# A change to a kernel

A Trainium2 kernel in raw Bass. Each change is traced through the code before it is run; then its result is given, and at the end why.

## The inputs

From the reference program:

~~~python
D_MODEL = 1024
BATCH = 1
SEQ = 512
DEPTH = 1
HEAD_DIM = 64
N_HEADS_SB = 8
N_HEADS_FOX = 8
D_SB = N_HEADS_SB * HEAD_DIM
D_FOX = N_HEADS_FOX * HEAD_DIM
D_MIX = D_SB + D_FOX
D_IN = 3 * D_SB + 3 * D_FOX + N_HEADS_FOX
D_FF = 2816
D_PLE = 256
BLOCK_Q = 128
EPS = 1e-6
FFN_RES_WEIGHT = 0.5
FORGET_BIAS_INIT = 3.0
kernel_name = "hybrid_stickbreak_fox_macaron_block"
_drawn_inputs = setup_inputs
def setup_inputs(seed: int = 0) -> dict:
    key = jax.random.key(seed)
    ks = iter(jax.random.split(key, 32))
    def dense(shape, fan_in):
        return jax.random.normal(next(ks), (DEPTH,) + shape, jnp.float32) * (fan_in ** -0.5)
    def gain(dim):
        return 1.0 + 0.02 * jax.random.normal(next(ks), (DEPTH, dim), jnp.float32)
    inp = {}
    inp["x"] = jax.random.normal(next(ks), (BATCH, SEQ, D_MODEL), jnp.float32)
    inp["p"] = jax.random.normal(next(ks), (DEPTH, BATCH, SEQ, D_PLE), jnp.float32)
    inp["ffn1_pre_g"] = gain(D_MODEL)
    inp["ffn1_w_gate"] = dense((D_MODEL, D_FF), D_MODEL)
    inp["ffn1_w_up"] = dense((D_MODEL, D_FF), D_MODEL)
    inp["ffn1_w_down"] = dense((D_FF, D_MODEL), D_FF)
    inp["ffn1_post_g"] = gain(D_MODEL)
    inp["mix_pre_g"] = gain(D_MODEL)
    inp["w_in"] = dense((D_MODEL, D_IN), D_MODEL)
    inp["b_forget"] = FORGET_BIAS_INIT + 0.5 * jax.random.normal(next(ks), (DEPTH, N_HEADS_FOX), jnp.float32)
    inp["sb_group_g"] = gain(D_SB)
    inp["fox_group_g"] = gain(D_FOX)
    inp["w_out"] = dense((D_MIX, D_MODEL), D_MIX)
    inp["mix_post_g"] = gain(D_MODEL)
    inp["ffn2_pre_g"] = gain(D_MODEL)
    inp["ffn2_w_gate"] = dense((D_MODEL, D_FF), D_MODEL)
    inp["ffn2_w_up"] = dense((D_MODEL, D_FF), D_MODEL)
    inp["ffn2_w_down"] = dense((D_FF, D_MODEL), D_FF)
    inp["ffn2_post_g"] = gain(D_MODEL)
    inp["ple_pre_g"] = gain(D_MODEL)
    inp["w_ple_gate"] = dense((D_MODEL, D_MODEL), D_MODEL)
    inp["w_ple_proj"] = dense((D_PLE, D_MODEL), D_PLE)
    inp["ple_post_g"] = gain(D_MODEL)
    return inp
def setup_inputs(seed=0):
    import zlib
    import numpy as np
    out = dict(_drawn_inputs(seed))
    spreads = {}
    factors = {'ffn1_pre_g': 3.938,
     'ffn1_post_g': 5.565,
     'mix_pre_g': 3.333,
     'sb_group_g': 23.919,
     'fox_group_g': 24.442,
     'mix_post_g': 12.32,
     'ffn2_pre_g': 24.019,
     'ffn2_post_g': 37.685,
     'ple_pre_g': 33.9,
     'ple_post_g': 24.111}
    for name, (base, spread) in spreads.items():
        noise = np.random.default_rng([zlib.crc32(name.encode()), seed]).standard_normal(out[name].shape)
        drawn = base * np.exp(spread * noise) if base else spread * noise
        out[name] = __import__('jax').numpy.asarray(drawn.astype(out[name].dtype))
    for name, factor in factors.items():
        out[name] = (out[name] * factor).astype(out[name].dtype)
    return out
~~~

## The kernel

This version passes the check below. Parts that the changes do not touch are left out, as marked.

~~~python
import concourse.bass as bass
from concourse import mybir
from contextlib import ExitStack
P = 128
SEQ = 512
D = 1024
DC = D // P
FF = 2816
FC = FF // P
HEADS = 8
HD = 64
TILES = HEADS // 2
# ... lines 13 to 26 left out
PLAIN = 3
UP_UNITS = PLAIN * STEP_UNITS
FAST = STEPS - PLAIN
# ... lines 30 to 69 left out
Z_AT = {0: (0, 0, 512), 3: (1, 0, 128), 1: (1, 128, 384), 2: (2, 0, 256)}
Z_BANKS = [[0], [3, 1], [2]]
Z_W = [512, 512, 256]
Z_COLS = sum(Z_W)
# ... lines 74 to 79 left out
L_AT = {3: (0, 0, 512), 2: (1, 0, 384), 0: (1, 384, 128), 1: (2, 0, 256)}
# ... lines 81 to 87 left out
X_PIECE = [i for i, (first, end) in enumerate(X_PIECES) for _ in range(first, end)]
# ... lines 89 to 102 left out
def build(nc, t, out):
# ... lines 104 to 108 left out
    with ExitStack() as ctx:
# ... lines 110 to 130 left out
        ones = sb("ones", [P, P])
# ... lines 132 to 143 left out
        def over_rows(first, count):
            return over[:, first - ALIAS_ROW:first - ALIAS_ROW + count, :]
# ... lines 146 to 195 left out
        bank = [ctx.enter_context(nc.psum_tensor(f"bank{i}", [P, SEQ], f32)) for i in range(8)]
        Z, O_BANK, G_BANK, L_BANKS, T_BANK = bank[0:3], bank[3], bank[4], [bank[5], bank[6]], bank[7]
# ... lines 198 to 209 left out
        gate_out, up_out, silu_done, h_f, hid_hi, hid_lo = map(sem, (
            "gate_out", "up_out", "silu_done", "h_full", "hid_hi", "hid_lo"))
        x_sum, xc_hi, xc_lo = sem("x_sum"), sem("xc_hi"), sem("xc_lo")
        block_loaded = [[sem(f"block_loaded{i}_{j}") for j in range(4)] for i in range(2)]
# ... lines 214 to 224 left out
        z_done, absz, exp_z, lnz, sp_full, sp_hi, sp_lo, tri_done, a_exp, a_hi, a_lo = map(sem, (
            "z_done", "absz", "exp_z", "lnz", "sp_full", "sp_hi", "sp_lo", "tri_done", "a_exp", "a_hi", "a_lo"))
# ... lines 227 to 245 left out
        def _(sp):
# ... lines 247 to 252 left out
            def load_unit(u, slot, src, k, size=4 * P):
                if not isinstance(u, int) or u >= SLOTS:
                    sp.wait_ge(w_lo, u - SLOTS + 1)
                dst = w_raw[:, slot, 0:size].rearrange("p (k n) -> p k n", k=k)
                sp.dma_start(dst, src).then_inc(raw_loaded[slot], 16)
            def load_fast(f, q, w):
                par = q % 2
                done = BLOCKS * (FAST * f + q - 2)
                for i, (kind, half) in enumerate(((0, 0), (1, 0), (1, 1), (0, 1))):
# ... lines 262 to 270 left out
                    c = slice(256 * (PLAIN + q), 256 * (PLAIN + q) + 256)
# ... lines 272 to 412 left out
        def _(pool):
# ... lines 414 to 417 left out
            pool.memset(ones[:, :], 1.0).then_inc(consts, 1)
# ... lines 419 to 458 left out
        def _(act):
# ... lines 460 to 481 left out
            def factor(n, slot, s_bank, count, half=0, c=slice(0, SEQ)):
                act.wait_ge(summed, SUM_AT[n] + half + 1)
                act.activation(rms[:, slot, c], s_bank[:, c], ACT.Ln, bias=eps_col[:, :], scale=1.0 / count).then_inc(ln_done, 1)
                act.wait_ge(ln_done, SUM_AT[n] + half + 1)
                act.activation(rms[:, slot, c], rms[:, slot, c], ACT.Exp, scale=-0.5).then_inc(rms_ready, 1)
            def factor_halves(n, banks):
                for h, c in enumerate(HALVES):
                    factor(n, 0, banks[h], D, h, c)
            def prep(stage, n, gain, used, between=None):
                g = GAIN_AT[gain]
                if used:
                    act.wait_ge(w_used, used)
                for i, k in enumerate(ORDER[stage]):
                    for h, c in enumerate(HALVES if i == 0 else (slice(0, SEQ),)):
                        act.wait_ge(x_ready, updated(stage, 0) - 1 + h if i == 0 else updated(stage, i))
                        act.activation(xg[:, 0, k, c], xT[:, k, c], ACT.Copy, scale=gains[:, g + k:g + k + 1]).then_inc(xg_hi, 1)
                    squares(n, i, xT[:, k, :])
                    if between:
                        between(i)
            def block_split_hi(f, q, k):
                n = BLOCKS * q + k
                before = ring_before(n)
                place = RING[n % len(RING)]
                if before is None:
                    act.wait_ge(w_used, U_UP[f] + RING_FREE[place])
                else:
                    act.wait_ge(block_used, BLOCKS * FAST * f + before + 1)
                if k in BLOCK_SUM:
                    act.wait_ge(block_sum, 4 * (FAST * f + q) + BLOCK_SUM[k])
                else:
                    act.wait_ge(block_loaded[q % 2][BLOCK_RAW[k]], 16 * (FAST // 2 * f + q // 2 + 1))
                act.activation(ring[0][place], raw_set[q % 2][BLOCK_RAW[k]], ACT.Copy).then_inc(block_hi, 1)
            def x_hi(f, j):
                act.wait_ge(x_sum, 12 * f + X_SUM[j])
                act.activation(xc[0][j], x_src[j], ACT.Copy).then_inc(xc_hi, 1)
            def hid_split_hi(f, s, slot):
                act.activation(hid[slot][0], hidden_f[:, ds(2 * s, 2), :], ACT.Copy).then_inc(hid_hi, 1)
            def up(f, pre_bank):
                n = N_FFN1_PRE if f == 0 else N_FFN2_PRE
                def split(u):
                    split_hi(U_UP[f] + u, u % SLOTS, after=U_UP[f] + u - SLOTS + 1)
                def hidden(s):
                    for a in range(2):
                        act.wait_ge(gate_out, 2 * (PLAIN * f + s) + a + 1)
                        act.activation(plain_tmp[a], plain_tmp[a], ACT.Silu).then_inc(silu_done, 1)
                if f == 0:
                    split(10)
                    factor(n, 0, pre_bank, D)
                    split(11)
                    hidden(0)
                    for u in range(12, 20):
                        split(u)
                        for j in {13: (0,), 16: (1,), 17: (2, 3), 18: (4, 5), 19: (6,)}.get(u, ()):
                            x_hi(f, j)
                    hidden(1)
                    split(20)
                    split(21)
                else:
                    split(12)
                    factor(n, 0, pre_bank, D)
                    split(13)
# ... lines 543 to 556 stand in the diff
                split(23)
                block_split_hi(f, 0, K_T1)
                block_split_hi(f, 0, K_T2)
                for q in range(FAST):
                    par, at = q % 2, FAST * f + q
                    last = q == FAST - 1
                    used = BLOCKS * at
                    block_split_hi(f, q, K_T3)
                    if q == 0:
                        hidden(2)
                    else:
                        act.wait_ge(gate2_done, at)
                        act.activation(sil[1 - par][:, 1, :], sil[1 - par][:, 1, :], ACT.Silu).then_inc(silu2_done, 1)
                    block_split_hi(f, q, K_G2)
                    act.wait_ge(block_used, used + K_G1 + 1)
                    if q >= 2:
                        act.wait_ge(fast_h, at - 1)
                    elif q == 1:
                        act.wait_ge(h_f, 2 * PLAIN * (f + 1))
                    act.activation(sil[par][:, 0, :], bank[4 * (1 - par)][:, :], ACT.Copy).then_inc(g1_copied, 1)
                    block_split_hi(f, q, K_T4)
                    block_split_hi(f, q, K_U2)
                    if not last:
                        block_split_hi(f, q + 1, K_G1)
                        block_split_hi(f, q + 1, K_T1)
                    else:
                        act.wait_ge(block_lo, BLOCKS * (FAST * f + FAST - 1))
                        act.wait_ge(h_f, 2 * PLAIN * f + 2)
                        hid_split_hi(f, 0, 0)
                        for i in range(2):
                            act.wait_ge(block_used, used + K_T3 + 1)
                            split_hi(U_DOWN[f] + i, i)
                    act.wait_ge(u_done, at + 1)
                    act.wait_ge(block_used, used + K_G2 + 1)
                    act.activation(sil[par][:, 0, :], bank[4 * (1 - par)][:, :], ACT.Silu).then_inc(silu1_done, 1)
                    if not last:
                        block_split_hi(f, q + 1, K_T2)
                act.wait_ge(gate2_done, FAST * (f + 1))
                act.activation(sil[1][:, 1, :], sil[1][:, 1, :], ACT.Silu).then_inc(silu2_done, 1)
                act.wait_ge(block_used, BLOCKS * FAST * (f + 1))
                for i in range(2, 4):
                    split_hi(U_DOWN[f] + i, i)
            def e_copy(r):
                act.wait_ge(e_done, r + 1)
                half, b = divmod(r, TB)
                act.activation(e_tok[TB * half + b], bank[PROJ_BANK[r]][:, :], ACT.Copy).then_inc(e_copied, 1)
            def split_ple(i, slot, used):
                act.wait_ge(w_used, used)
                act.wait_ge(ple_loaded[slot], 8 * (i - slot) + 16)
                act.activation(ple_row(0, i), ple_raw[slot].unsqueeze(1), ACT.Copy).then_inc(ple_hi, 1)
            def down(f):
                n = N_FFN1_POST if f == 0 else N_FFN2_POST
                base = U_DOWN[f] + 4 * BODY_STEPS
                act.preload_act_table_set("natural_log_exp_and_others")
                def step(s, slot):
                    act.wait_ge(w_used, U_DOWN[f] + 4 * s)
# ... lines 613 to 669 left out
            def softplus(hd):
                for b in range(3):
                    e = el[:, 512 * b:512 * b + Z_W[b]]
                    act.wait_ge(z_done, 3 * hd + b + 1)
                    act.activation(e, Z[b][:, 0:Z_W[b]], ACT.Abs).then_inc(absz, 1)
# ... lines 675 to 678 left out
                for b in range(3):
                    c = slice(512 * b, 512 * b + Z_W[b])
                    act.wait_ge(sp_full, 3 * hd + b + 1)
# ... lines 682 to 712 left out
            def mixer_tile(j, more):
                for hh in range(2):
# ... lines 715 to 722 left out
                    def unit(x):
                        if more:
# ... lines 725 to 734 left out
                    if hh == 0:
                        v_split(j, 0)
                        v_split(j, 1)
                        if not more:
# ... lines 739 to 741 left out
                    if hh == 1 and more:
# ... lines 743 to 745 left out
                    for b in range(3):
                        c = slice(512 * b, 512 * b + Z_W[b])
                        act.activation(el[:, c], Z[b][:, 0:Z_W[b]], ACT.Exp).then_inc(a_exp, 1)
# ... lines 749 to 751 left out
                    if hh == 0 and more:
                        unit(0)
                        unit(1)
                    if hh == 1 and not more:
# ... lines 756 to 758 left out
                    if hh == 1 and more:
# ... lines 760 to 773 left out
                    for b in range(3):
                        c = slice(512 * b, 512 * b + Z_W[b])
                        act.wait_ge(pt_done, 3 * hd + b + 1)
                        act.activation(pt_r[0][:, c], PT_BANKS[b][:, 0:Z_W[b]],
# ... lines 778 to 783 left out
                    else:
                        if more:
# ... lines 786 to 788 left out
                        if not more:
# ... lines 790 to 793 left out
                        if more:
# ... lines 795 to 909 left out
        def _(dve):
# ... lines 911 to 974 left out
                def between(k):
                    if k >= 2:
                        ahead(base, 0, stride, k - 2)
                return between
            def block_split_lo(f, q, k):
                n = BLOCKS * q + k
                place = RING[n % len(RING)]
                dve.wait_ge(block_hi, BLOCKS * FAST * f + n + 1)
                dve.tensor_tensor(ring[1][place], raw_set[q % 2][BLOCK_RAW[k]], plain(ring[0][place]), SUB).then_inc(block_lo, 1)
            def add_block(f, q, into, other, loaded):
                raw = raw_set[q % 2]
                dve.wait_ge(block_loaded[q % 2][loaded], 16 * (FAST // 2 * f + q // 2 + 1))
                dve.tensor_tensor(raw[into], raw[into], raw[other], ADD).then_inc(block_sum, 1)
            def make_t1(f, q):
                dve.wait_ge(block_lo, BLOCKS * (FAST * f + q) + K_G1 + 1)
                add_block(f, q, RAW_G1, RAW_U1, RAW_U1)
            def make_t3(f, q):
                dve.wait_ge(block_sum, 4 * (FAST * f + q) + SUM_T1)
                add_block(f, q, RAW_U1, RAW_U2, RAW_U2)
            def make_t2(f, q):
                dve.wait_ge(block_lo, BLOCKS * (FAST * f + q) + K_T1 + 1)
                add_block(f, q, RAW_G1, RAW_U2, RAW_U2)
            def make_t4(f, q):
                dve.wait_ge(block_lo, BLOCKS * (FAST * f + q) + K_G2 + 1)
                add_block(f, q, RAW_G1, RAW_G2, RAW_G2)
            def x_part(f, i):
                at = 12 * f
                if i < DC:
                    g = GAIN_AT[("ffn1_pre_g", "ffn2_pre_g")[f]]
                    dve.scalar_tensor_tensor(xn[:, i, :], xT[:, i, :], gains[:, g + i:g + i + 1], rms[:, 0, :],
                                             MUL, MUL).then_inc(x_sum, 1)
                elif i == DC:
                    dve.wait_ge(x_sum, at + DC)
                    dve.tensor_tensor(xs[K_T1], xn[:, 4:8, TOK[1]], xn[:, 0:4, TOK[1]], SUB).then_inc(x_sum, 1)
                elif i == DC + 1:
                    dve.tensor_tensor(xs[K_T3], xn[:, 0:4, TOK[0]], xn[:, 0:4, TOK[1]], SUB).then_inc(x_sum, 1)
                elif i == DC + 2:
                    dve.wait_ge(x_sum, at + DC + 1)
                    dve.tensor_tensor(xs[K_T2], xs[K_T1], xn[:, 0:4, TOK[0]], ADD).then_inc(x_sum, 1)
                elif i == DC + 3:
                    dve.wait_ge(x_sum, at + DC + 3)
                    dve.tensor_tensor(xs[K_U2], xs[K_T2], xn[:, 4:8, TOK[0]], SUB).then_inc(x_sum, 1)
                else:
                    j = i - DC - 4
                    dve.wait_ge(xc_hi, BLOCKS * f + j + 1)
                    dve.tensor_tensor(xc[1][j], x_src[j], plain(xc[0][j]), SUB).then_inc(xc_lo, 1)
            def hid_split_lo(f, s, slot):
                dve.wait_ge(hid_hi, STEPS * f + 1 + s)
                dve.tensor_tensor(hid[slot][1], hidden_f[:, ds(2 * s, 2), :], plain(hid[slot][0]), SUB).then_inc(hid_lo, 1)
            def up(f):
                n = N_FFN1_PRE if f == 0 else N_FFN2_PRE
                def split(u):
                    lo_of(U_UP[f] + u + 1, u % SLOTS)
                def plain_out(s):
                    banks = bank[4 * (s % 2):4 * (s % 2) + 4]
                    done = U_UP[f] + STEP_UNITS + STEP_UNITS * s
                    if s == 0 and f == 1:
                        done += 4
                    dve.wait_ge(w_used, done)
                    for a in range(2):
                        dve.tensor_tensor(plain_tmp[a], banks[a][:, :], rms[:, 0, :], MUL).then_inc(gate_out, 1)
                    for a in range(2):
                        dve.scalar_tensor_tensor(plain_tmp[2 + a], banks[2 + a][:, :], -1.0, rms[:, 0, :], MUL, MUL)\
                           .then_inc(up_out, 1)
                    for a in range(2):
                        at = 2 * (PLAIN * f + s) + a + 1
                        dve.wait_ge(silu_done, at)
                        dve.wait_ge(up_out, at)
                        dve.tensor_tensor(hidden_f[:, 2 * s + a, :], plain_tmp[a], plain_tmp[2 + a], MUL).then_inc(h_f, 1)
                if f == 0:
                    split(10)
                    split(11)
                    dve.wait_ge(rms_ready, SUM_AT[n] + 1)
                    dve.wait_ge(const_hi, 1)
                    x_part(f, 0)
                    x_part(f, 1)
                    plain_out(0)
                    for u in range(12, 20):
                        split(u)
                        for i in range(2):
                            x_part(f, 2 * (u - 11) + i)
                    plain_out(1)
                    split(20)
                    x_part(f, 18)
                    split(21)
                else:
                    for u in range(12, 16):
# ... lines 1062 to 1077 stand in the diff
                block_split_lo(f, 0, K_G1)
                make_t1(f, 0)
                split(22)
                make_t3(f, 0)
                split(23)
                block_split_lo(f, 0, K_T1)
                make_t2(f, 0)
                block_split_lo(f, 0, K_T2)
                def tokens(ap):
                    return ap.rearrange("p t (a n) -> p t a n", a=2)
                def up1(q):
                    at, banks = FAST * f + q, bank[4 * (1 - q % 2):4 * (1 - q % 2) + 4]
                    dve.wait_ge(block_used, BLOCKS * at + K_U2 + 1)
                    dve.wait_ge(gate2_done, at + 1)
                    u = nup[q % 2][:, 0, :]
                    dve.tensor_tensor(u, banks[1][:, :], u, ADD).then_inc(up1_done, 1)
                def fast_hidden(q):
                    at = FAST * f + q
                    dve.wait_ge(silu1_done, at + 1)
                    dve.wait_ge(silu2_done, at + 1)
                    dve.wait_ge(up1_done, at + 1)
                    s = PLAIN + q
                    out = hidden_f[:, 2 * s:2 * s + 2, :].rearrange("p a (t n) -> p t a n", t=2)
                    dve.tensor_tensor(out, tokens(sil[q % 2]), tokens(nup[q % 2]), MUL).then_inc(fast_h, 1)
                for q in range(FAST):
                    at, banks = FAST * f + q, bank[4 * (1 - q % 2):4 * (1 - q % 2) + 4]
                    used = BLOCKS * at
                    last = q == FAST - 1
                    u, up2 = (nup[q % 2][:, i, :] for i in range(2))
                    if q == 0:
                        block_split_lo(f, q, K_T3)
                        plain_out(2)
                    else:
                        up1(q - 1)
                        block_split_lo(f, q, K_T3)
                    block_split_lo(f, q, K_G2)
                    make_t4(f, q)
                    if q:
                        fast_hidden(q - 1)
                    block_split_lo(f, q, K_T4)
                    block_split_lo(f, q, K_U2)
                    dve.wait_ge(block_used, used + K_T2 + 1)
                    dve.wait_ge(g1_copied, at + 1)
                    dve.tensor_tensor(u, sil[q % 2][:, 0, :], banks[3][:, :], SUB).then_inc(u_done, 1)
                    if not last:
                        block_split_lo(f, q + 1, K_G1)
                    else:
                        hid_split_lo(f, 0, 0)
                    dve.wait_ge(block_used, used + K_T3 + 1)
                    dve.wait_ge(u_done, at + 1)
                    dve.tensor_tensor(up2, banks[2][:, :], u, ADD).then_inc(t_done, 1)
                    dve.wait_ge(t_done, at + 1)
                    dve.tensor_tensor(up2, banks[1][:, :], up2, ADD).then_inc(up2_done, 1)
                    if not last:
                        make_t1(f, q + 1)
                        make_t3(f, q + 1)
# ... lines 1134 to 1204 left out
            def softplus(hd, b):
                c = slice(512 * b, 512 * b + Z_W[b])
                dve.wait_ge(lnz, 3 * hd + b + 1)
                dve.scalar_tensor_tensor(spf[:, c], Z[b][:, 0:Z_W[b]], 0.0, el[:, c], MAX, ADD).then_inc(sp_full, 1)
            def softplus_lo(hd):
                for b in range(3):
                    c = slice(512 * b, 512 * b + Z_W[b])
# ... lines 1212 to 1255 left out
            def mixer_tile(j, more):
                for hh in range(2):
# ... lines 1258 to 1266 left out
                    def unit(x):
                        if more:
# ... lines 1269 to 1271 left out
                    def project_out(g):
                        if more:
# ... lines 1274 to 1291 left out
                    if hh == 0:
                        v_split(j, 0)
                        v_split(j, 1)
                        if not more:
# ... lines 1296 to 1298 left out
                    if hh == 1 and more:
# ... lines 1300 to 1303 left out
                    for b in range(3):
                        c = slice(512 * b, 512 * b + Z_W[b])
# ... lines 1306 to 1308 left out
                    if hh == 0 and more:
                        unit(0)
                        unit(1)
                    if hh == 1 and not more:
# ... lines 1313 to 1316 left out
                    if hh == 1 and more:
# ... lines 1318 to 1331 left out
                    for b in range(3):
                        c = slice(512 * b, 512 * b + Z_W[b])
                        dve.wait_ge(pt_hi, 3 * hd + b + 1)
                        dve.tensor_tensor(pt_r[1][:, c], PT_BANKS[b][:, 0:Z_W[b]],
# ... lines 1336 to 1345 left out
                    else:
                        if more:
# ... lines 1348 to 1351 left out
                        if not more:
# ... lines 1353 to 1356 left out
                        if more:
# ... lines 1358 to 1395 left out
            for i in range(DC // 2):
# ... lines 1397 to 1417 left out
                for a in range(2):
                    split = 2 * i + a == DC - 1
                    if a == 0:
                        dve.wait_ge(fox_done, i + 1)
                    elif not split:
                        dve.wait_ge(w_used, pair_unit(i, 2) + 1)
                    for h, c in enumerate(HALVES if split else (slice(0, SEQ),)):
                        if split and h == 0:
                            dve.wait_ge(last_half, 1)
                        if split and h == 1:
                            dve.wait_ge(w_used, pair_unit(i, 2) + 1)
                        out_half(1, a, c, LAST_Y[h] if split else None)
# ... lines 1430 to 1459 left out
                                             MUL, ADD).then_inc(out_ready, 1)
                gated(2 * b)
                gained(2 * b)
                if last:
                    r = 2 * b + 1
                    for i, c in enumerate(LAST_COLS):
                        gated(r, c, i)
                        e = e_tok[TB + b][:, c]
                        dve.scalar_tensor_tensor(sq[:, 1, c], e, 1.0, e, MUL, MUL, accum_out=stat[:, 0, i:i + 1])\
                           .then_inc(e_squared, 1)
                        if i == 0:
                            gained(r, c)
                            dve.wait_ge(e_squared, 2 * b + 2)
                            dve.tensor_tensor(cols[:, 2, b:b + 1], cols[:, 1, b:b + 1], stat[:, 0, 0:1], ADD)\
                               .then_inc(post_part, 1)
                    dve.wait_ge(e_squared, 2 * b + 3)
                    dve.wait_ge(post_part, 1)
                    dve.tensor_tensor(cols[:, 3, b:b + 1], cols[:, 2, b:b + 1], stat[:, 0, 1:2], ADD).then_inc(post_sum, 1)
                    gained(r, LAST_COLS[1])
                else:
                    gated(2 * b + 1)
                    gained(2 * b + 1)
                    dve.wait_ge(e_squared, 2 * b + 2)
                    dve.tensor_tensor(cols[:, 3, b:b + 1], cols[:, 1, b:b + 1], cols[:, 2, b:b + 1], ADD).then_inc(post_sum, 1)
                dve.wait_ge(eg_out, 2 * b + 2 + last)
                dve.wait_ge(post_ready, b + 1)
                dve.wait_ge(xt_done, 2 * b + 1)
                finish(2 * b)
                dve.wait_ge(xt_done, 2 * b + 2)
                for c in LAST_COLS if last else (slice(0, SEQ),):
                    finish(2 * b + 1, c)
        @block.tensor
        def _(pe):
            def product(dst, w_hi_ap, w_lo_ap, m_hi, m_lo, start, stop):
                pe.matmul(dst, w_hi_ap, m_hi, start=start, stop=False, skip_group_check=True)
                pe.matmul(dst, w_lo_ap, m_hi, start=False, stop=False, skip_group_check=True)
                return pe.matmul(dst, w_hi_ap, m_lo, start=False, stop=stop, skip_group_check=True)
            def blocks(dst, slot, col, m_hi, m_lo, start, stop):
                return product(dst, w_slot(0, slot, col), w_slot(1, slot, col), m_hi, m_lo, start, stop)
            def first_blocks(stage, dsts, slot, cols):
                k = ORDER[stage][0]
                for h, c in enumerate(HALVES if stage else (slice(0, SEQ),)):
                    at = 9 * stage + h if stage else 1
                    if not stage:
                        pe.wait_ge(w_hi, 1)
                    pe.wait_ge(xg_hi, at)
                    for dst, col in zip(dsts, cols):
                        pe.matmul(dst[:, c], w_slot(0, slot, col), xg[:, 0, k, c], start=h == 0, stop=False, skip_group_check=True)
                    if not stage:
                        pe.wait_ge(w_lo, 1)
                    for dst, col in zip(dsts, cols):
                        pe.matmul(dst[:, c], w_slot(1, slot, col), xg[:, 0, k, c], start=False, stop=False, skip_group_check=True)
                    pe.wait_ge(xg_lo, at)
                    for dst, col in zip(dsts, cols):
                        pe.matmul(dst[:, c], w_slot(0, slot, col), xg[:, 1, k, c], start=False, stop=False, skip_group_check=True)
# ... lines 1515 to 1520 stand in the diff
            def sum_halves(n, banks):
                pe.wait_ge(added, ADD_AT[n + 1])
                for h, c in enumerate(HALVES):
                    pe.matmul(banks[h][:, c], ones[:, :], acc[:, 0, c], start=True, stop=False, skip_group_check=True)
                if n == N_MIX_POST:
                    pe.wait_ge(squared, SQ_AT[n] + 7)
                    for h, c in enumerate(HALVES):
                        pe.matmul(banks[h][:, c], ones[:, :], sq[:, 0, c], start=False, stop=False, skip_group_check=True)
                for h, c in enumerate(HALVES):
                    if n == N_MIX_POST:
                        pe.wait_ge(squared, SQ_AT[n] + 8 + h)
                        rest = sq
                    else:
                        pe.wait_ge(last_two, 2 * HALVED.index(n) + h + 1)
                        rest = acc
                    pe.matmul(banks[h][:, c], ones[:, :], rest[:, 1, c], start=False, stop=True,
                              skip_group_check=True).then_inc(summed, 1)
            def up(f, stage):
                n = N_FFN1_PRE if f == 0 else N_FFN2_PRE
                def step(s, st, number):
                    for q in range(4):
                        for kind in range(2):
                            j = 2 * q + kind
                            if number or j:
                                pe.wait_ge(w_lo, U_UP[f] + j + 1 + STEP_UNITS * s)
                            if number == 1 and j == 1:
                                pe.wait_ge(ln_done, SUM_AT[n] + 1)
                            if number >= 2 and q == 0:
                                pe.wait_ge(up_out, 2 * PLAIN * f + 2 * s - 2)
                            for kk in range(2):
                                k = 2 * q + kk
                                if number == 0 and j == 0 and k == 0:
                                    first_blocks(stage, [bank[a][:, :] for a in range(2)], 0, [0, P])
                                    continue
                                if number == 0:
                                    pe.wait_ge(xg_lo, x_at(stage, k))
                                for a in range(2):
                                    last = blocks(bank[4 * st + 2 * kind + a][:, :], j % SLOTS, 256 * kk + P * a,
                                                  xg[:, 0, k, :], xg[:, 1, k, :], k == 0, k == DC - 1)
                            last.then_inc(w_used, 1)
                            if number == 0 and j == 6:
                                sum_rows(n, bank[7])
                def first_steps():
                    for q in range(4):
                        chunks = [(kk, i) for kk in range(2) for i in range(3)] if q == 0 else \
                            [(kk, i) for i in range(3) for kk in range(2)]
                        for kk, i in chunks:
                            u, k = 3 * q + i, 2 * q + kk
                            s, kind = FIRST_THREE[i]
                            pe.wait_ge(w_lo, U_UP[1] + u + 1)
                            if q == 0 and kk == 0 and i == 0:
                                first_blocks(2, [bank[a][:, :] for a in range(2)], 0, [0, P])
                                continue
                            pe.wait_ge(xg_lo, x_at(2, k))
                            for a in range(2):
# ... lines 1576 to 1600 left out
            def fast_step(f, q):
                at, banks = FAST * f + q, bank[4 * (1 - q % 2):4 * (1 - q % 2) + 4]
                for k in range(BLOCKS):
# ... lines 1604 to 1606 left out
                    if k == 0 and q < 2:
                        pe.wait_ge(up_out, 2 * (PLAIN * f + 2 + q))
# ... lines 1609 to 1673 left out
            def mixer_start():
# ... lines 1675 to 1701 left out
                for j in range(3, TILE_UNITS):
# ... lines 1703 to 1706 left out
                    if j == 8:
                        pe.wait_ge(xg_lo, x_at(1, DC - 1))
                        pe.wait_ge(wf_lo, 1)
                        for k in range(DC):
                            for part in range(2):
                                last = pe.matmul(bank[3][:, :], wf_cols[:, k, :], xg[:, part, k, :], start=k == 0 and part == 0,
                                                 stop=k == DC - 1 and part == 1, skip_group_check=True)
# ... lines 1714 to 1716 left out
            def first_scores(tile, hh):
# ... lines 1718 to 1720 left out
                for b in range(3):
                    for c in Z_BANKS[b]:
                        _, at, w = Z_AT[c]
                        dst = Z[b][:, at:at + w]
                        for k in (k_twice, k_low):
                            pe.matmul(dst, k[hh][:, c * P:(c + 1) * P], q_both[hh][:, c * P:SEQ],
                                      start=at == 0 and k is k_twice, stop=False, skip_group_check=True)
                    masked = P * len(Z_BANKS[b])
                    pe.matmul(Z[b][:, 0:masked], ident_r, mask_sb[:, 0:masked], start=False, stop=True,
                              skip_group_check=True).then_inc(z_done, 1)
# ... lines 1731 to 1735 left out
            def mixer_tile(j, more):
                for hh in range(2):
                    hd = 2 * j + hh
                    def project(g, halves=(0, 1)):
                        if not more:
                            return
                        for kh in halves:
                            x = 6 * hh + 2 * g + kh
                            pe.wait_ge(w_lo, U_MIX + TILE_UNITS + x + 1 + TILE_UNITS * j)
                            if kh == 0:
                                pe.wait_ge(hold_ready, 4 + 3 * hh + g + 6 * j)
                            for kk in range(4):
                                k = 4 * kh + kk
                                last = blocks(G_BANK[:, :], x % SLOTS, P * kk, xg[:, 0, k, :], xg[:, 1, k, :],
                                              k == 0, k == DC - 1)
                            last.then_inc(w_used, 1)
                    def parts(x):
                        if more:
                            return
                        for r, b in zip(PART_AT[hh][x], PART_BANKS[hh][x]):
                            pe.wait_ge(w_lo, U_OUT + r + 1)
                            if b == 7:
                                pe.wait_ge(v_lo, 2 * TILES)
                            if b == 0:
                                pe.wait_ge(a_exp, 3 * hd + 2)
                            if r == 0:
                                pe.wait_ge(hold_ready, 6 * TILES - 2)
                                pe.wait_ge(o_out, 2 * TILES - 3)
                            if r in BANK4_FREE:
                                pe.wait_ge(part_lo, BANK4_FREE[r])
                            for k in range(TILES - 1):
                                last = blocks(bank[b][:, :], (U_OUT + r) % SLOTS, P * k, oT[0][:, k, :], oT[1][:, k, :],
                                              k == 0, k == TILES - 2)
                            last.then_inc(w_used, 1)
                    def logits(b):
                        lb, at, w = L_AT[b]
                        lbank = L_BANKS[lb % 2]
                        dst = lbank[:, at:at + w]
                        pe.matmul(dst, qf_both[hh][:, b * P:(b + 1) * P], kf_twice[hh][:, 0:w], start=at == 0, stop=False,
                                  skip_group_check=True)
                        last = pe.matmul(dst, q_aug[hh][:, b * P:(b + 1) * P], k_aug[hh][:, 0:w], start=False, stop=False,
                                         skip_group_check=True)
                        if b == 2:
                            return last
                        first = 2 * P if b == 0 else at + b * P
                        return pe.matmul(lbank[:, first:at + (b + 1) * P], ident_r, mask_fx[:, 0:at + (b + 1) * P - first],
                                         start=False, stop=True, skip_group_check=True)
                    def first_logits():
                        pe.wait_ge(first_v, 2)
                        pe.wait_ge(qk_lo, 8 * j + 6 + 2 * hh)
                        pe.wait_ge(fx_doubled[hh], 64 * j + 64)
                        logits(3).then_inc(l_done, 1)
                        logits(2)
                        logits(0).then_inc(l_done, 1)
                    if not more:
                        first_logits()
                    project(0)
                    parts(0)
                    if more:
                        first_logits()
                    if hh == 0:
                        pe.wait_ge(hold_ready, 6 * j + 4)
# ... lines 1798 to 1803 stand in the diff
                        for jc in range(c, TB):
                            jb, jat, jw = Z_AT[jc]
                            off = at + (jc - c) * P
                            lhs = tri_r if jc == c else full_r
                            for part in range(2):
                                last = pe.matmul(Z[b][:, off:off + jw], lhs, sp_r[part][:, 512 * jb + jat:512 * jb + jat + jw],
                                                 start=False, stop=(jc == TB - 1 and part == 1), skip_group_check=True)
                    last.then_inc(tri_done, 1)
                    pe.wait_ge(p_exp, 4 * hd + 1)
                    logits(1).then_inc(l_done, 1)
                    project(1)
                    parts(1)
                    def weigh(kind, a):
                        for c in range(TB):
                            b, at, w = Z_AT[c]
                            first = 512 * b + at
                            v = v_cols[kind][:, (2 * c + hh) * P:(2 * c + hh + 1) * P]
                            for part in range(2):
                                last = pe.matmul(O_BANK[:, c * P:SEQ], v, a[part][:, first:first + w], start=c == 0 and part == 0,
                                                 stop=c == TB - 1 and part == 1, skip_group_check=True)
                        last.then_inc(o_done, 1)
                    pe.wait_ge(a_lo, 3 * hd + 3)
                    pe.wait_ge(o_added, 2 * hd + 1)
                    if hh == 0:
                        pe.wait_ge(v_lo, 2 * j + 2)
                    weigh(0, sp_r)
                    pe.wait_ge(p_scaled, 4 * hd + 4)
                    for b in range(3):
                        tbank = PT_BANKS[b]
                        if tbank is T_BANK and not more:
                            pe.wait_ge(part_lo, T_PART[hh])
                        for c in Z_BANKS[b]:
                            _, at, w = Z_AT[c]
                            for q in range(c, TB):
                                lb, lat, _ = L_AT[q]
                                first = 512 * lb + lat + c * P
                                last = pe.transpose(tbank[:, at + (q - c) * P:at + (q - c + 1) * P],
                                                    pr[:, first:first + P], ident[:, :])
                        last.then_inc(pt_done, 1)
                    if hh == 0:
                        first_scores(j, 1)
                    project(2)
                    parts(2)
                    pe.wait_ge(pt_lo, 3 * hd + 3)
                    pe.wait_ge(o_added, 2 * hd + 2)
                    weigh(1, pt_r)
                    if hh == 1 and more:
                        first_scores(j + 1, 0)
            pe.wait_ge(consts, 1)
            keep_busy(14, bank[0])
            pe.wait_ge(consts, IDENT)
            up(0, 0)
            down(0)
            pe.wait_ge(pad_zero, 10)
            mixer_start()
            pe.sem_inc(o_done, 1)
# ... lines 1860 to 1862 left out
            def first_halves(i):
# ... lines 1864 to 1870 left out
                for a in range(2):
                    if i:
                        pe.wait_ge(part_lo, EVICTED)
                        for part in range(2):
                            pe.matmul(banks[a][:, :], ident_r, xg[:, part, 2 * i + a, :], start=part == 0, stop=False,
                                      skip_group_check=True)
# ... lines 1877 to 1879 left out
            def second_halves(i):
# ... lines 1881 to 1904 left out
                for q in range(2):
# ... lines 1906 to 1914 left out
                    if i == 0 and q == 0:
                        pe.wait_ge(added, ADD_AT[N_FOX + 1])
                        pe.matmul(bank[6][:, :], ones[:, :], acc[:, 0, :], start=True, stop=True).then_inc(summed, 1)
                        pe.matmul(bank[7][:, :], ones[:, :], acc[:, 1, :], start=True, stop=True).then_inc(summed, 1)
# ... lines 1919 to 1945 left out
            for k in range(DC):
# ... lines 1947 to 1952 left out
                if k == 6:
                    pe.wait_ge(added, ADD_AT[N_PLE_PRE + 1])
                    for b in range(TB):
                        last = pe.matmul(bank[0][:, b:b + 1], acc[:, 0, b * P:(b + 1) * P], ones[:, 0:1], start=True, stop=True)
# ... lines 1957 to 1961 left out
            for r in range(4, 8):
# ... lines 1963 to 1968 left out
                for x in {5: (4, 5), 7: (6, 7)}.get(r, ()):
# ... lines 1970 to 1990 left out
~~~

## The check

Each version is built for the chip and then run in the instruction-level simulator with its race detector on. The run must end, and the outputs must be finite and agree with the reference within bounds. A version can fail by a data race, a semaphore race, a deadlock, NaN or inf, wrong values, a read of memory that it has not written, or a refusal by the build. The simulator fills memory that was never written with NaN and refuses most reads of bytes that still belong to an earlier tile. The race detector takes semaphore waits and drains, with what follows from them, as order. Queue order serves between TensorE's matmuls and transposes, except in the row-tile case below; on another engine it does not order a compute instruction's write after an earlier compute instruction's read, whatever the distance. It also counts as data races, when nothing orders them, two engines on one PSUM bank and 32-partition quadrant, reads included; two matmuls from different row tiles of one tiling mode into one bank and quadrant; and two Pool instructions in which different Q7 cores both read or both write the same 16 partitions, the cores being counted from each operand's start partition. A wait on an engine's compute instruction covers its earlier compute instructions. Most reads of SBUF or PSUM bytes last written under another tensor's name are refused, padding included.

## Change 1, to the kernel above

~~~diff
--- before.py
+++ after.py
@@ -543,14 +543,14 @@
                     split(14)
                     x_hi(f, 0)
                     split(15)
+                    x_hi(f, 1)
                     hidden(0)
                     for u in range(16, 20):
                         split(u)
-                        for j in {17: (1,), 18: (2, 3), 19: (4, 5)}.get(u, ()):
+                        for j in {16: (2,), 17: (3,), 18: (4, 5), 19: (6,)}.get(u, ()):
                             x_hi(f, j)
                     hidden(1)
                     split(20)
-                    x_hi(f, 6)
                     split(21)
                 block_split_hi(f, 0, K_G1)
                 split(22)
@@ -1062,16 +1062,20 @@
                         split(u)
                         if u == 12:
                             dve.wait_ge(rms_ready, SUM_AT[n] + 1)
-                        for i in range(2):
-                            x_part(f, 2 * (u - 12) + i)
+                        for i in range(3):
+                            x_part(f, 3 * (u - 12) + i)
                     plain_out(0)
-                    for u in range(16, 20):
-                        split(u)
-                        for i in range(2):
-                            x_part(f, 2 * (u - 12) + i)
+                    split(16)
+                    x_part(f, 12)
+                    split(17)
+                    x_part(f, 13)
+                    x_part(f, 14)
+                    split(18)
+                    x_part(f, 15)
+                    split(19)
+                    x_part(f, 16)
                     plain_out(1)
                     split(20)
-                    x_part(f, 16)
                     x_part(f, 17)
                     split(21)
                     x_part(f, 18)
@@ -1515,6 +1519,9 @@
             def keep_busy(count, dst):
                 for _ in range(count):
                     pe.matmul(dst[:, 0:P], ones[:, :], ones[:, :], start=True, stop=True)
+            def keep_warm(count, dst):
+                for _ in range(count):
+                    pe.matmul(dst, ones[:, :], ones[:, :], start=False, stop=False, skip_group_check=True)
             def sum_rows(n, s_bank, slot=0):
                 pe.wait_ge(added, ADD_AT[n + 1])
                 pe.matmul(s_bank[:, :], ones[:, :], acc[:, slot, :], start=True, stop=True).then_inc(summed, 1)
@@ -1798,6 +1805,8 @@
                         pe.wait_ge(o_added, 2 * hd + 1)
                         v_transpose(0)
                         v_transpose(1)
+                    if not more and hh == 0:
+                        keep_warm(18, Z[2][:, Z_W[2]:Z_W[2] + P])
                     pe.wait_ge(sp_lo, 3 * hd + 3)
                     for c in range(TB):
                         b, at, w = Z_AT[c]
~~~

### Trace

1. The hunks in order.
 - ACT `up`, f=1: `x_hi(f, 1)` moves before `hidden(0)`, 2 and 3 move to units 16 and 17, 4 and 5 stay at 18, and 6 moves to 19. Touched: `xc[0][j]`, `x_sum`, `xc_hi`.
 - DVE `up`, f=1: three `x_part` per unit for u=12..15 (parts 0..11 before `plain_out(0)`), then 12 after split 16, 13 and 14 after 17, 15 after 18, 16 after 19, 17 after 20, 18 after 21. Touched: `xn`, `xs`, `xc[1]`, `x_sum`, `xc_lo`.
 - PE: a new helper `keep_warm`, an fp32 ones-by-ones matmul with `start=False` and no increment.
 - PE `mixer_tile`: on the last tile (`not more`, j=3, hh=0, hd=6), 18 such matmuls go into `Z[2][:, 256:384]`, which is bank 2, before `pe.wait_ge(sp_lo, 21)`.

2. Are all the parts still made once and in order? For u=12 the parts are 0,1,2; for u=14 they are 6,7,8; for u=15 they are 9,10,11. Then come 12, 13, 14, 15, 16, 17, 18. All nineteen appear in ascending order, so the meaning of each `x_sum` value (12f+1 to 12f+12) and each `xc_lo` value is unchanged. ACT's j order is 0,1,2,3,4,5,6, so `xc_hi` values keep their meaning too.

3. Are the inner waits of the sums met? With f=1, `at` is 12. Part 8 waits `x_sum >= 20`, met by parts 0..7. Part 9 reads only `xn`, covered by that wait. Part 10 waits 21, which part 8 gives. Part 11 waits 23, which part 10 gives. Each wait refers to earlier DVE instructions, so none can hang.

4. Can ACT and DVE block each other? DVE's `split(15)` needs ACT's high half of unit 15, which follows `x_hi(f, 0)`. DVE now has nine sums issued before its `split(15)`, where it had six. `X_SUM[0]` is left out, but an earlier supply of the same counter cannot add a block here. The new `x_hi(f, 1)` follows ACT's `split(15)`. DVE can then finish split 15 and parts 9, 10 and 11, so all twelve sums exist before `plain_out(0)`. Any `X_SUM[1]` up to 12 is therefore met without needing `hidden(0)`.

5. The later trips. DVE part 12 after split 16 waits `xc_hi >= 7f+1` if BLOCKS is 7, as the seven parts indicate; `x_hi(0)` was issued before ACT's split 15. Part 13 needs `x_hi(1)`, issued before `hidden(0)`. Part 14 needs `x_hi(2)`, issued after ACT's split 16 and before its split 17, which DVE's `split(17)` already needs. Part 15 needs `x_hi(3)`, which is before ACT's split 18. Part 16 needs `x_hi(4)`, which is before split 19. Parts 17 and 18 need j=5 and 6, both before ACT's `hidden(1)`. `hidden(1)` waits `gate_out` from `plain_out(1)`, which DVE reaches after part 16. No cycle closes among these edges.

6. Could the earlier writes reach live bytes? `xs` is written before `plain_out(0)` rather than after. It reads `xn`, and its readers wait through `x_sum`. `plain_out` writes `plain_tmp`, and later sums already coexisted with live `plain_tmp`. The placement lines of `xs` and `xc` are left out, so an alias with a mixer buffer cannot be tested. No printed line shows one.

7. Are the new matmuls legal? `ones` is [128, 128] and set by `pool.memset`, and PE waits `consts` before its first use. The output is 128 fp32 columns, bytes 1024 to 1536 of bank 2, inside one 2 KiB bank. `Z_AT[2] = (2, 0, 256)` puts scores only in columns 0..255, so the columns are disjoint.

8. Does `start=False` harm the open Z group? The PSUM page of the Trainium skill says that a start matmul clears written-bits, over the whole bank, and that other matmuls add or overwrite by column. `first_scores` started bank 2 at `at == 0`, so the first warm matmul overwrites columns 256..383 and the next ones add 128 each. The Z columns keep data and bits, and softplus and the `a_exp` exponential read `Z[b][:, 0:Z_W[b]]`, which is 0..255. Neither values nor NaN are at stake.

9. Who else touches bank 2 then? After `first_scores(3, 0)` raises `z_done` to 21, ACT runs `act.activation(e, Z[b][:, 0:Z_W[b]], ACT.Abs)` for b=2. Then DVE runs `scalar_tensor_tensor(spf[:, c], Z[b][:, 0:Z_W[b]], 0.0, el[:, c], MAX, ADD).then_inc(sp_full, 1)`. Both read all partitions of bank 2. Disjoint columns do not help: the same page says that two engines on one bank and quadrant collide whatever the address, and the check counts reads too.

10. Which PE wait orders those reads before `keep_warm`? `sp_lo >= 21` would cover both, because `sp_lo` follows `sp_hi`, `sp_full`, `lnz` and `absz`. It stands after the new call. Waits before it on this trip are `first_v`, `qk_lo >= 30`, `fx_doubled >= 256`, any in `parts(0)`, `hold_ready >= 22`, and `o_added >= 13`.

11. Could one of those follow softplus(6)? `hold_ready >= 22` is the value the preceding tile's last projection leads to (`4 + 3*hh + g + 6*j` reaches 21 before it is issued). `o_added >= 13` is the previous head's second output, whose `weigh(1)` precedes `first_scores(3, 0)`. Its inputs are ready before z_done, so nothing in its data requires softplus(6). `qk_lo` and `fx_doubled` concern the q/k operands of tile 3, which are also independent of Z. A queue position on DVE or ACT could tie them, and many of those lines are left out. `v_transpose` is left out as well.

12. `parts(0)` may wait `w_lo`, whose place relative to softplus is likewise left out. The `a_exp` wait there is for bank 0 only, and `a_exp` 20 would require the later tri matmuls, so it cannot be met before this point. No printed wait covers `sp_full` 21.

13. Weighing. The reordering of x parts closes on counters. The riskiest access is `keep_warm` on bank 2, issued before the one printed wait (`sp_lo`) that proves ACT and DVE are done with that bank. The printed order leaves PE writing bank 2 while Abs or the softplus add reads it. The forecast is a PSUM bank race. The doubt is an unseen DVE order in which `o_added`, `qk_lo` or `w_lo` already follows softplus.

Verdict before the run: it fails with a data race (chance of passing: 40 in 100).

### Result

The version failed with a data race.

~~~text
PsumBankConflict: PSUM bank conflict (core 0): Activation READ(bank2) and the earlier PE WRITE(bank2) both use PSUM bank 2, partitions 0-31, and nothing orders them: the earlier instruction is PE instruction #3257 and engine Activation is only synchronized with PE instructions through #3229.
Prior Instruction I-7743 :  PE Matmult out=[dt.float32@bank2_set+256:[[512, 128], [1, 128]]] in=[dt.float32@ones_set:[[128, 128], [1, 128]], dt.float32@ones_set:[[128, 128], [1, 128]]] start_tensor_calc=False stop_tensor_calc=False tile_size=(128, 128) tile_position=(0, 0) 
Current Instruction I-1707 : ACT Activation wait:S[z_done]>=R[Activation_tmp_1704] out=[dt.float32@scratch_set+4096:[[11264, 128], [1, 256]]] in=[dt.float32@bank2_set:[[512, 128], [1, 256]], 0, 1, 0] func=ActivationFunctionType.Abs  update:S[absz]++1
~~~

## Trying a fix

Steps 9 and 10 found it: PE #3257 is a `keep_warm` write to bank 2, columns 256 to 383, and Activation's `Abs` reads bank 2 while synchronized only through #3229. A repair must put `sp_full` 21 before the call, proving that both engines' softplus reads have ended.

~~~diff
--- before.py
+++ after.py
@@ -1807,4 +1807,5 @@
                         v_transpose(1)
                     if not more and hh == 0:
+                        pe.wait_ge(sp_full, 3 * hd + 3)
                         keep_warm(18, Z[2][:, Z_W[2]:Z_W[2] + P])
                     pe.wait_ge(sp_lo, 3 * hd + 3)
~~~

At hd=6 the wait is for 21. DVE's third add follows `lnz`, which follows `Abs`, so both readers have left bank 2. The following `sp_lo` wait already needs those adds, so no new cycle should appear. The later Exp is likely behind `tri_done`, which follows the warm matmuls on PE. The main risk is the reordered `x_part` and `x_hi` work: left-out placements of `xs` and `xc` could hide a second race. Chance of passing: 80 in 100.

The patched version failed with a data race.

~~~text
RaceCondition: Single-core race (core 0)
WRITE(over_49) without proper synchronization with prior op READ(over_49) which is DVE instruction #785, but this WRITE is only synchronized with DVE instructions through #784.
Prior Instruction I-4132 : DVE TensorTensor wait:S[up_out]>=7 out=[dt.float32@scratch_set:[[11264, 128], [1, 512]]] in=[dt.float32@over_49_set+6144:[[8192, 128], [1, 512]], dt.float32@over_49_set+7168:[[8192, 128], [1, 512]]] op=AluOpType.mult  update:S[h_full]++1
Current Instruction I-4155 : DVE TensorTensor wait:S[w_used]>=152 out=[dt.float32@over_49_set+6144:[[8192, 128], [1, 512]]] in=[dt.float32@bank4_set:[[512, 128], [1, 512]], dt.float32@rms_set:[[1024, 128], [1, 512]]] op=AluOpType.mult  update:S[gate_out]++1
~~~

### A second try, on top of the first

The bank 2 conflict is gone; a fault that it hid now shows. With f=1, DVE #785 is the a=0 product of `plain_out(0)`: it waits `up_out` 7 and reads `plain_tmp[0]` at +6144. The first gate product of `plain_out(1)`, after `w_used` 152, overwrites it and is ordered only through #784; queue order does not serve. Before the change, part 10 followed `plain_out(0)` and its `x_sum` 21 wait counted part 8, also issued after it, which covered #785. Change 1 put parts 8 to 11 into units 14 and 15, so those waits now precede the read. The buffers' reuse needs its own wait: `h_f` at 2 * (PLAIN * f + s), here 8, covers both products. Placed in `plain_out`, it guards every later step.

~~~diff
--- before.py
+++ after.py
@@ -1032,4 +1032,6 @@
                         done += 4
                     dve.wait_ge(w_used, done)
+                    if s:
+                        dve.wait_ge(h_f, 2 * (PLAIN * f + s))
                     for a in range(2):
                         dve.tensor_tensor(plain_tmp[a], banks[a][:, :], rms[:, 0, :], MUL).then_inc(gate_out, 1)
~~~

Each step adds two to `h_f`, so the waits are 2 and 4 for f=0, and 8 and 10 for f=1. Every counted product is earlier on DVE, so no wait can block, and all four `plain_tmp` buffers are covered. The moved parts lose no other printed ordering before `make_t3` waits on `block_sum`. What remains is a left-out alias of `xs` or `xc` in parts 17 and 18 or in later work. Chance of passing: 84 in 100.

The patched version passed the check.

The passing run confirms both waits under the check; the patched version was not run on a chip. They cure the two reported faults. The `h_f` wait also acts at f=0 and at s=2, where the kernel before the change passed without it. The first patch gives up warm matmuls while softplus still reads bank 2: they start only after `sp_full` 21. The first try said that a repair must put `sp_full` 21 before the call. That is too strong: by step 10, the `sp_lo` 21 wait would order the same reads if it stood before the call. The moved sums and conversions were not tested apart.

## Why change 1 failed

The deciding rule for bank 2 is the PSUM page's: two engines may not use one bank and quadrant at once, whatever the columns. Before the change, the next PE writes to bank 2 at this point were the tri matmuls, behind `sp_lo`. That `lnz` follows `Abs` rests on left-out lines, and is likely by its use of `el`.

The second fault falls under the check's rule that queue order on DVE does not order a write after an earlier read. Moving an instruction that waits on its own engine's counter can therefore remove the order of buffers that it never names.

A chip would be harmed by the first fault if the accesses overlap: the PSUM page has a TensorE write against a ScalarE read in one bank and quadrant raise `PSUM_COLLISION`, mostly with wrong read data. This kernel was not run on one. For the second fault, the message reports an order missing under the check's rule, not a wrong value; nothing printed here shows that a chip would go wrong on those two DVE instructions.

The trace in hindsight. The forecast of a bank race was right. Steps 9 and 10 decided it: the reads in ACT and DVE, and `sp_lo >= 21` standing after the new call. Step 1 has one false detail: `x_hi` 4 and 5 do not stay at unit 18, since the diff moves them there from unit 19; step 5 uses the new places, so nothing else rests on it. The message settles the doubt of steps 11 to 13 for the pair it names: no left-out wait ordered it. Steps 6, 11 and 12 rested on left-out lines.

Steps 2, 3 and 13 asked only whether the waits are met and whether the counts keep their meaning. None asked which reads those waits had ordered. The run of the first patch showed that the moved sums had also ordered `plain_out(1)`'s write of `plain_tmp` after the earlier reads, and the patched version passed with that order restored.

To carry over. When filler matmuls are added to unused columns of a PSUM bank, check that every ACT and DVE access to that bank and quadrant, read or write, is ordered before or after them, since disjoint columns do not separate the accesses. When instructions with waits are moved, check also which later accesses those waits had ordered.
